# A change to a kernel

A Trainium2 kernel in raw Bass for eight cores. Each change is traced through the code before it is run; then its result is given, and at the end why.

## The inputs

From the reference program:

~~~python
D_MODEL = 1024
BATCH = 8
SEQ = 2048
DEPTH = 1
MEM_LEN = 256
EPS = 1e-6
RET_HEADS = 4
RET_DK = 128
RET_DV = 256
CHUNK = 128
ROPE_BASE = 10000.0
Q_W = RET_HEADS * RET_DK
V_W = RET_HEADS * RET_DV
LRU_WIDTH = 1024
LRU_BLOCKS = 8
LRU_BLOCK = LRU_WIDTH // LRU_BLOCKS
CONV_W = 4
LRU_C = 8.0
IN_W = 2 * Q_W + 2 * V_W + 2 * LRU_WIDTH
N_BRANCH = 2
D_FF = 2816
X_HEADS = 4
X_HD = D_MODEL // X_HEADS
kernel_name = "hybrid_retention_rglru_macaron_xattn"
def setup_inputs(seed: int = 0) -> dict:
    key = jax.random.key(seed)
    ks = iter(jax.random.split(key, 64))
    def nrm(shape, scale):
        return jax.random.normal(next(ks), shape, jnp.float32) * scale
    def gain(shape):
        return 1.0 + nrm(shape, 0.02)
    L, D = DEPTH, D_MODEL
    lam_a = jax.random.uniform(next(ks), (L, LRU_WIDTH), jnp.float32, 0.9, 0.999)
    return {
        "x": nrm((BATCH, SEQ, D), 1.0),
        "mem": nrm((BATCH, MEM_LEN, D), 1.0),
        "ffn1_norm": gain((L, D)),
        "ffn1_w1": nrm((L, D, D_FF), D ** -0.5),
        "ffn1_w3": nrm((L, D, D_FF), D ** -0.5),
        "ffn1_w2": nrm((L, D_FF, D), D_FF ** -0.5),
        "mix_norm": gain((L, D)),
        "w_in": nrm((L, D, IN_W), D ** -0.5),
        "ret_gn": gain((L, V_W)),
        "w_ret_o": nrm((L, V_W, D), V_W ** -0.5),
        "conv_w": nrm((L, CONV_W, LRU_WIDTH), CONV_W ** -0.5),
        "conv_b": nrm((L, LRU_WIDTH), 0.01),
        "w_rgate": nrm((L, LRU_BLOCKS, LRU_BLOCK, LRU_BLOCK), LRU_BLOCK ** -0.5),
        "b_rgate": nrm((L, LRU_WIDTH), 0.01),
        "w_igate": nrm((L, LRU_BLOCKS, LRU_BLOCK, LRU_BLOCK), LRU_BLOCK ** -0.5),
        "b_igate": nrm((L, LRU_WIDTH), 0.01),
        "lru_lambda": jnp.log(lam_a) - jnp.log1p(-lam_a),
        "w_lru_o": nrm((L, LRU_WIDTH, D), LRU_WIDTH ** -0.5),
        "w_branch_gate": nrm((L, D, N_BRANCH * D), D ** -0.5),
        "b_branch_gate": nrm((L, N_BRANCH * D), 0.01),
        "w_out": nrm((L, D, D), D ** -0.5),
        "xattn_norm": gain((L, D)),
        "mem_norm": gain((L, D)),
        "w_xq": nrm((L, D, D), D ** -0.5),
        "w_xk": nrm((L, D, D), D ** -0.5),
        "w_xv": nrm((L, D, D), D ** -0.5),
        "w_xo": nrm((L, D, D), D ** -0.5),
        "ffn2_norm": gain((L, D)),
        "ffn2_w1": nrm((L, D, D_FF), D ** -0.5),
        "ffn2_w3": nrm((L, D, D_FF), D ** -0.5),
        "ffn2_w2": nrm((L, D_FF, D), D_FF ** -0.5),
        "final_norm": gain((D,)),
    }
~~~

## The kernel

This version passes the check below. Parts that the changes do not touch are left out, as marked.

~~~python
import math
import heapq
import contextlib
import numpy as np
import concourse.bass as bass
import concourse.mybir as mybir
from concourse.bass_utils import run_bass_kernel_spmd
F32 = mybir.dt.float32
BF16 = mybir.dt.bfloat16
F16 = mybir.dt.float16
I32 = mybir.dt.int32
AF = mybir.ActivationFunctionType
# ... lines 13 to 31 left out
class H:
    __slots__ = ("name", "lw", "lr", "vb")
    def __init__(self, name="", vb=None):
        self.name = name
        self.vb = vb
        self.lw = None
        self.lr = []
class Op:
    __slots__ = ("eng", "fn", "id", "deps", "cost", "tab", "dma", "succ", "nd", "ready", "fin", "st", "touch",
                 "pos", "marked", "idx", "sem", "semval", "prev", "clock", "key", "tie")
class Banks:
    def __init__(self, prog, keep=1, cap=8):
        self.prog, self.keep, self.cap = prog, keep, cap
        self.tiles = []
    def next(self):
        v = len(self.prog.tiles)
        self.prog.tiles.append(self)
        self.tiles.append(v)
        self.prog.hb.append(H("bank", v))
        return v
class BankAPs:
    def __init__(self, nc, prog):
        self.t = [nc.alloc_psum_tensor("bank%d" % i, [128, 512], F32) for i in range(8)]
# ... lines 55 to 57 left out
class Prog:
    def __init__(self, plan=None):
        self.ops = []
# ... lines 61 to 63 left out
        self.bankmap = plan["bank"] if plan else None
        self.first = set()
        self.tie = None
    def add(self, eng, fn, reads=(), writes=(), cost=0.0, tab=None, dma=0):
        op = Op()
        op.eng, op.fn, op.id, op.cost, op.tab, op.dma = eng, fn, len(self.ops), cost, tab, dma
        deps = {}
        touch = set()
        for h in reads:
            if h.lw is not None:
                deps[h.lw.id] = h.lw
            if h.vb is not None:
                touch.add(h.vb)
                for r in h.lr:
                    if r.eng != eng:
                        deps[r.id] = r
        for h in writes:
            if h.lw is not None:
                deps[h.lw.id] = h.lw
            for r in h.lr:
                deps[r.id] = r
            if h.vb is not None:
                touch.add(h.vb)
# ... lines 87 to 91 left out
        op.deps = list(deps.values())
        op.touch = touch
        op.tie = self.tie
        self.ops.append(op)
        return op
    def schedule(self, plan=None):
        ops = self.ops
        for op in ops:
# ... lines 100 to 102 left out
        for op in ops:
# ... lines 104 to 106 left out
        for op in reversed(ops):
            m = 0.0
            for x in op.succ:
                v = bl[x.id] + lat(op, x.eng)
                if v > m:
                    m = v
            bl[op.id] = m + op.cost + (DMA_LAT if op.dma else 0.0)
            op.key = -bl[op.id]
        for op in ops:
            if op.tie is not None:
                op.key = min(op.key, op.tie.key)
# ... lines 118 to 124 stand in the diff
                if op.dma:
                    op.key = ls[op.id] - (2e9 if op.id in self.first else 1e9)
        nt = len(self.tiles)
        left = [0] * nt
        first = [None] * nt
        for op in ops:
            for v in op.touch:
                left[v] += 1
                if first[v] is None:
# ... lines 134 to 136 left out
        for v in range(nt):
            if first[v] is not None:
                assert first[v].id not in acq
                acq[first[v].id] = v
# ... lines 141 to 153 left out
        def can_take(op):
            v = acq[op.id]
# ... lines 156 to 164 left out
            b = min(free, key=lambda x: (freeat[x], x))
# ... lines 166 to 182 left out
        for op in ops:
# ... lines 184 to 186 left out
        def candidate(e):
            t = tfree[e]
            best = None
            for op in avail[e]:
# ... lines 191 to 198 left out
                elif e == "pe" and op.id in acq:
# ... lines 200 to 204 left out
                k = (st, op.key, op.id)
# ... lines 206 to 208 left out
        n = len(ops)
        stale = set(ENGS)
        while n:
# ... lines 212 to 227 left out
            if op.id in acq:
                v = acq[op.id]
# ... lines 230 to 236 left out
                if prevtile[b] is not None:
                    h = self.hb[prevtile[b]]
                    extra.setdefault(op.id, []).extend(x.id for x in ([h.lw] + h.lr))
# ... lines 240 to 247 left out
            if op.dma:
# ... lines 249 to 252 left out
                if gate is not None:
                    extra.setdefault(op.id, []).append(gate.id)
                w.append(op)
                s2 = max(end, ringfree[e])
                need = op.dma * DMA_NS_PER_B
                end = s2 + need
                for q in DMAQ:
                    if q != e:
                        other = min(need, max(0.0, ringfree[q] - s2))
# ... lines 262 to 288 left out
        self.span = max(op.fin for op in ops)
        self.order = order
        return {"order": {e: [o.id for o in order[e]] for e in ENGS}, "bank": phys, "extra": extra,
                "time": [(o.st, o.fin) for o in ops]}
    def latest(self, plan):
        ops = self.ops
# ... lines 295 to 298 left out
        later = [[] for _ in ops]
        for i, ds in plan["extra"].items():
            if not ops[i].dma:
                for d in ds:
                    later[d].append(i)
        ls = [0.0] * len(ops)
        st = plan["time"]
        span = max(f for _, f in st)
        for op in sorted(ops, key=lambda o: (-st[o.id][0], -o.id)):
            dur = op.cost + op.dma * DMA_NS_PER_B + (DMA_LAT if op.dma else 0.0)
            m = span - dur
            for x in op.succ:
                v = ls[x.id] - lat(op, x.eng) - dur
                if v < m:
                    m = v
            for i in later[op.id]:
                v = ls[i] - lat(op, ops[i].eng) - dur
                if v < m:
                    m = v
            if op.id in nxt:
                v = ls[nxt[op.id]] - op.cost
                if v < m:
                    m = v
            ls[op.id] = m
        return ls
    def apply(self, plan):
        ops = self.ops
        assert len(ops) == len(plan["time"])
        self.order = {e: [ops[i] for i in plan["order"][e]] for e in ENGS}
        for e in ENGS:
            for i, op in enumerate(self.order[e]):
                op.pos = i
        for op, (st, fin) in zip(ops, plan["time"]):
            op.st, op.fin = st, fin
        for i, ds in plan["extra"].items():
            have = {d.id for d in ops[i].deps}
            for d in ds:
                if d not in have:
                    ops[i].deps.append(ops[d])
    def emit(self, nc):
        self.apply(self.plan)
        order = self.order
        for op in self.ops:
# ... lines 342 to 354 left out
        total = len(self.ops)
        n = 0
        while n < total:
            moved = False
            for e in ENGS:
                while ptr[e] < len(order[e]):
                    op = order[e][ptr[e]]
                    if any(d.id not in done for d in op.deps):
# ... lines 363 to 365 left out
                    deps = list(op.deps)
                    if op.dma and op.prev is not None:
                        deps.append(op.prev)
                    deps.sort(key=lambda d: -d.fin)
# ... lines 370 to 388 left out
                    waits[op.id] = wl
# ... lines 390 to 395 left out
                    done.add(op.id)
# ... lines 397 to 407 left out
        with contextlib.ExitStack() as st:
# ... lines 409 to 411 left out
            def run(ename, eng):
                waited = {}
                for op in order[ename]:
                    ws = {}
                    for d in waits[op.id]:
# ... lines 417 to 420 left out
                        if waited.get(id(s), 0) >= v:
                            continue
                        waited[id(s)] = v
                        ws[id(s)] = (s, v)
# ... lines 425 to 439 left out
class View:
    __slots__ = ("ap", "hs")
    def __init__(self, ap, hs):
        self.ap = ap
        self.hs = list(hs)
def esize(dt):
    return 2 if dt in (BF16, F16) else 4
# ... lines 447 to 456 left out
    def buf(self, name, off, dt, n):
        es = esize(dt)
        off = int(round(off))
        assert off % 32 == 0 and off + n * es <= self.kb * 1024, (name, off, n)
        t = self.nc.alloc_sbuf_tensor_at(name, [128, n], dt, offset=self.base + off)
        return Buf(self, t, off, dt, n)
class Buf:
    def __init__(self, ar, t, off, dt, n):
        self.ar, self.t, self.off, self.dt, self.n = ar, t, off, dt, n
    def v(self, start=0, *shape):
        if not shape:
            shape = (self.n - start,)
        n = int(np.prod(shape))
        assert start + n <= self.n
        ap = self.t[:, start:start + n]
        if len(shape) == 2:
            ap = ap.rearrange("p (a b) -> p a b", a=shape[0])
        elif len(shape) == 3:
            ap = ap.rearrange("p (a b c) -> p a b c", a=shape[0], b=shape[1])
        es = esize(self.dt)
        b0 = self.off + start * es
        b1 = b0 + n * es
        return View(ap, self.ar.h[b0 // GRAN:(b1 - 1) // GRAN + 1])
T = 2048
D = 1024
KC = 8
TB = 512
NTB = 4
NM = 22
EPS = 1e-6
MEM = 256
# ... lines 488 to 493 left out
KB = 1024
# ... lines 495 to 511 left out
GKEEP = 1
RWU = 5
TR1 = 14
TR2 = 8
TR3 = 16
PASSES = 3
VERB = 0
GEV = [0, 1, 0, 1]
GCAP = 2
EARLY = 2
GSCHED = [0, 0, 0, 1, 1, 2, 2, 1, 1, 1, 1, 1, 1, 1, 1, 0]
MSCHED = [2, 4, 4, 4, 4] + [0] * 11
KT_DVE = True
# ... lines 525 to 531 stand in the diff
ORDER0 = "x0 r x1 w0 x2 x3 w1 x4 w2 x5 x6 x7 w3 x8 x9 w4 x10 x11 x12 x13 x14 x15"
WIN0 = 3
WAVE = 4
CHUNKS = [4] + [2] * 9
def act_cost(n, nap=0):
    return 120 + 0.9 * n + 93 * nap
def dve_cost(n, f=1.08):
    return 130 + f * n
def pool_cost(n, f=2.13):
    return 170 + f * n
# ... lines 542 to 544 left out
def build(stage=None):
    if stage is None:
        stage = STAGE
    _, P = record(stage, None)
    plan = P.schedule()
    best = P.span, plan
    for _ in range(PASSES):
# ... lines 552 to 556 left out
    P.span, plan = best
    build.prog = P
    nc, P = record(stage, plan)
    P.emit(nc)
    return nc
def record(stage, plan):
    nc = bass.Bass("TRN2", target_bir_lowering=False)
    P = Prog(plan)
    def dram(name, shape, kind="ExternalInput", dt=F32):
        return nc.dram_tensor(name, list(shape), dt, kind=kind).ap()
    x_d = dram("x", [T, D])
    mem_d = dram("mem", [MEM, D])
    w13_d = [dram("f%d_w13" % i, [NM, 128, 2 * KC * 128]) for i in (1, 2)]
    w2_d = [dram("f%d_w2" % i, [NM, 128, D]) for i in (1, 2)]
# ... lines 571 to 584 left out
    park_d = nc.dram_tensor("park", [T, D], F32).ap()
# ... lines 586 to 588 left out
    gate_d = nc.dram_tensor("gate_scr", [KC, 128, 2 * T], F16).ap()
# ... lines 590 to 592 left out
    h_park = [H("park%d" % i) for i in range(16)]
# ... lines 594 to 612 left out
    A = Arena(nc, ARENA_KB)
    banks = BankAPs(nc, P)
    hbk = P.hb
    X = A.buf("X", 0, F32, 16 * D)
    X2 = A.buf("X2", 96 * KB, F32, 8 * D)
    hTb = A.buf("hT", 64 * KB, BF16, NTB * KC * TB)
    hTh = A.buf("hTh", 64 * KB, F16, NTB * KC * TB)
    HID = [A.buf("HID%d" % i, o * KB, BF16, 4 * NM * 128) for i, o in enumerate((0, 22, 96, 118))]
    WS = [A.buf("WS%d" % i, (140 + 7 * i) * KB, F16, 28 * 128) for i in range(NSLOT)]
    WSB = [A.buf("WSB%d" % i, (140 + 7 * i) * KB, BF16, 2 * D) for i in range(NSLOT)]
    W2 = A.buf("W2", 154 * KB, BF16, NM * D)
# ... lines 624 to 629 stand in the diff
            self.hb = [A.buf("%sHB%d" % (name, i), o * KB, dt, D) for i, o in enumerate(offs)]
            self.junk = A.buf(name + "JK", junk * KB, BF16, D)
            self.hc = [A.buf("%sHC%d" % (name, i), o * KB, F16, D) for i, o in enumerate(offs)]
            self.dt = dt
            self.to = to or dt
            self.n = 0
            self.rowbuf = A.buf(name + "ROW", row * KB, F32, D)
    N1 = Norm("n1", (128, 130, 132, 134), 44, BF16, 60, F16)
    NX = Norm("nx", (56, 58), 199, BF16, 60)
    NQ = Norm("nq", (165, 167, 169, 171), 173, BF16, 112)
# ... lines 640 to 652 stand in the diff
    XW = A.buf("XW", 108 * KB, BF16, 2 * D)
    def xt(tt):
        return X.v(tt * D, D)
    def xh(tt, half):
        return X.v(tt * D + half * 512, 512)
    def hT(tb, k):
        return hTb.v((tb * KC + k) * TB, TB)
    def hT_tb(tb, b=None):
        return (b or hTb).v(tb * KC * TB, KC, TB)
    def hhs(tb, half=None):
        if half is None:
            return hTb.v(tb * KC * TB, KC * TB).hs
        return [hTb.v((tb * KC + k) * TB + half * 256, 256).hs[0] for k in range(KC)]
    def mm_group(out_ap, bank, pairs, extra_reads=(), cols=512, start=True, stop=True, skip=False, writes=()):
        def fn(e):
            ins = None
            n = len(pairs)
            for i, (l, r) in enumerate(pairs):
                ins = e.matmul(out_ap, l, r, start=(start and i == 0), stop=(stop and i == n - 1), skip_group_check=skip)
            return ins
        P.add("pe", fn, reads=extra_reads, writes=[hbk[bank]] + list(writes), cost=len(pairs) * mm_cost(cols))
# ... lines 674 to 687 left out
    def dve(fn, reads, writes, n, f=1.08):
        P.add("dve", fn, reads=reads, writes=writes, cost=dve_cost(n, f))
    def pool(fn, reads, writes, cost):
        P.add("pool", fn, reads=reads, writes=writes, cost=cost)
    def sp_dma(out, in_, reads, writes, nbytes):
        P.add("sp", lambda e: e.dma_start(out=out, in_=in_), reads=reads, writes=writes, cost=400, dma=nbytes)
# ... lines 694 to 704 left out
    def load_x(tt, after=()):
        v = x0(tt)
        sp_dma(v.ap, x_d[tt * 128:(tt + 1) * 128, :], list(after), v.hs, 128 * D * 4)
    ROWIDX = {"ffn1_norm": 0, "mix_norm": 1, "xattn_norm": 2, "ffn2_norm": 3, "final_norm": 4, "mem_norm": 5}
    def load_row(name, nb, after=()):
        v = nb.rowbuf.v()
        r = ROWIDX[name]
        sp_dma(v.ap, bass.AP(rows_d.tensor, r * D, [[0, 128], [1, D]]), list(after), v.hs, 128 * D * 4)
# ... lines 713 to 723 left out
    def tiny(out, in0, s1, s2, op0, op1=None):
        dve(lambda e: e.tensor_scalar(out, in0, s1, s2, op0) if op1 is None else e.tensor_scalar(out, in0, s1, s2, op0, op1),
            cst.hs, cst.hs, 1)
    def consts_late(gate):
# ... lines 728 to 733 left out
        sp_dma(pc.ap, prm_d, gate, pc.hs, 128 * NPCOL * 4)
# ... lines 735 to 764 left out
        act(cc(17), cc(16), AF.Exp, cst.hs, cst.hs, 1, tab=S_EXP)
        act(cc(18), cc(17), AF.Ln, cst.hs, cst.hs, 1, tab=S_LN, bias=cc(1), scale=-1.0)
# ... lines 767 to 774 left out
        dve(lambda e: e.tensor_tensor(io_g.ap, io_g.ap, io_h.ap, ALU.subtract), io_g.hs + io_h.hs, io_g.hs, 256)
        dve(lambda e: e.tensor_tensor(io_g.ap, io_g.ap, io_h.ap, ALU.subtract), io_g.hs + io_h.hs, io_g.hs, 256)
        dve(lambda e: e.scalar_tensor_tensor(epsr.ap, io_g.ap, cc(19), io_h.ap, ALU.mult, ALU.add),
            io_g.hs + io_h.hs + cst.hs, epsr.hs, 256)
        for h in range(4):
            lo = cc(1) if h == 0 else cc(10 + h)
            dve(lambda e, lo=lo, h=h: e.tensor_tensor(cc(20 + h), lo, cc(11 + h), ALU.subtract), cst.hs, cst.hs, 1)
            dve(lambda e, h=h: e.tensor_scalar(sel.ap[:, h * 128:(h + 1) * 128], onesb.ap, cc(20 + h), None, ALU.mult),
                onesb.hs + cst.hs, sel.hs, 128)
    def centre_v(h):
        w = WVS.v(0, KC, 256)
        m = WVM.v()
        o = WVB.v(0, KC, 256)
        sp_dma(WVS.v().ap, wv_d[h], [], w.hs, 128 * KC * 256 * 4)
        dve(lambda e: e.tensor_reduce(m.ap, w.ap, mybir.AxisListType.X, ALU.add), w.hs, m.hs, KC * 256)
        dve(lambda e: e.tensor_scalar(m.ap, m.ap, 1.0 / 256.0, None, ALU.mult), m.hs, m.hs, 8)
        mb = bass.AP(m.ap.tensor, m.ap.offset, [list(m.ap.ap[0]), [1, KC], [0, 256]])
        dve(lambda e: e.tensor_tensor(o.ap, w.ap, mb, ALU.subtract), w.hs + m.hs, o.hs, KC * 256)
# ... lines 793 to 799 stand in the diff
                dve(lambda e: e.tensor_scalar(c.ap, a.ap, math.pi, -TWO_PI, ALU.is_gt, ALU.mult), a.hs, c.hs, TB, 0.6)
            else:
                dve(lambda e: e.tensor_scalar(c.ap, a.ap, -math.pi, TWO_PI, ALU.is_lt, ALU.mult), a.hs, c.hs, TB, 0.6)
            dve(lambda e: e.tensor_tensor(a.ap, c.ap, a.ap, ALU.add), a.hs + c.hs, a.hs, TB)
        def clamp():
            dve(lambda e: e.tensor_scalar(a.ap, a.ap, PI_LO, -PI_LO, ALU.min, ALU.max), a.hs, a.hs, TB, 0.6)
        pool(lambda e: e.iota(bi.ap, [[1, TB]], base=tb * TB, channel_multiplier=0), [], b.hs, 1000)
        dve(lambda e: e.tensor_copy(a.ap, bi.ap), b.hs, a.hs, TB, 0.6)
        dve(lambda e: e.tensor_scalar(a.ap, a.ap, cc(4), None, ALU.mult), a.hs + cst.hs, a.hs, TB, 0.6)
        dve(lambda e: e.tensor_scalar(bi.ap, a.ap, 1.0 / TWO_PI, None, ALU.mult), a.hs, b.hs, TB, 0.6)
# ... lines 810 to 815 left out
        act(b.ap, a.ap, AF.Sin, a.hs, b.hs, TB, tab=S_SIN)
        dve(lambda e: e.tensor_scalar(b.ap, b.ap, cc(5), None, ALU.mult), b.hs + cst.hs, b.hs, TB, 0.6)
        sp_dma(rope_d[1][:, tb * TB:(tb + 1) * TB], b.ap, b.hs, [h_rope[1][tb]], 128 * TB * 4)
# ... lines 819 to 821 left out
        act(c.ap, a.ap, AF.Sin, a.hs, c.hs, TB, tab=S_SIN)
        sp_dma(rope_d[0][:, tb * TB:(tb + 1) * TB], c.ap, c.hs, [h_rope[0][tb]], 128 * TB * 4)
# ... lines 824 to 826 left out
        hs = [h_stat[j]]
# ... lines 828 to 832 left out
    def norm_T(nb, src, row, j, dst_ap, dst_hs, bk):
# ... lines 834 to 837 left out
        dve(lambda e: e.scalar_tensor_tensor(hb.ap, src.ap, r, row.ap, ALU.mult, ALU.mult),
            src.hs + rh + row.hs, hb.hs, D)
        if bk is None:
# ... lines 841 to 847 left out
        b = bk.next()
# ... lines 849 to 861 left out
    def norm_x(nb, src, tt, row, bk):
        tb, j = divmod(tt, 4)
        d = hT_tb(tb, hTh if nb.to is F16 else hTb)
        norm_T(nb, src, row, tt, d.ap[:, :, j * 128:(j + 1) * 128], hhs(tb, j // 2), bk)
    out_ops = []
    def final_tile(src, tt, row):
        r, rh = rstd_of(NE, src.ap, src.hs, tt)
        o = OST.v((tt % 2) * D, D)
        dve(lambda e: e.scalar_tensor_tensor(o.ap, src.ap, r, row.ap, ALU.mult, ALU.mult),
            src.hs + rh + row.hs, o.hs, D)
        sp_dma(out_d[tt * 128:(tt + 1) * 128, :], o.ap, o.hs, [h_out], 128 * D * 4)
        out_ops.append(P.ops[-1])
    MORDER = [0, 1, 2] + list(range(11, 16)) + list(range(3, 11)) + list(range(16, 22))
    class FFN:
# ... lines 876 to 880 left out
        def load13(self, after=((), ())):
# ... lines 882 to 886 left out
            for r in range(2):
                v = raw.v(r * D, D)
                wdma(v.ap, w13_d[self.which][m][:, r * D:(r + 1) * D], list(after[r]), v.hs, 128 * D * 4)
# ... lines 890 to 892 left out
            b12, b22, b11, b21 = (s.v(i * 512, 512) for i in (2, 3, 0, 1))
            t2, t3, t4 = (s.v(i * 512, 512) for i in (4, 5, 6))
            self.pend = [(t3, b22, b12), (b12, b12, b11), (t2, b22, b12), (t4, b21, t2)]
# ... lines 896 to 899 left out
        def wsum(self, m, pend=None):
            for d, x, y in pend or self.pend:
                f = (lambda e, d=d, x=x, y=y: e.tensor_tensor(d.ap, x.ap, y.ap, ALU.subtract))
# ... lines 903 to 906 left out
        def load2(self, m):
            v = W2.v(m * D, D)
            wdma(v.ap, w2_d[self.which][m], [], v.hs, 128 * D * 4)
        def sums(self, p):
            a, b = 2 * p, 2 * p + 1
            q = [hTh.v((t * KC + 4 * k) * TB, 4 * TB) for t in (a, b) for k in range(2)]
            s1, s2, s4 = (SUM[p].v(i * 4 * TB, 4 * TB) for i in range(3))
            for d, x, y, op in ((s1, q[2], q[3], ALU.add), (q[2], q[0], q[2], ALU.subtract), (s2, s1, q[0], ALU.subtract),
                                (s4, q[1], s2, ALU.subtract)):
                dve(lambda e, d=d, x=x, y=y, op=op: e.tensor_tensor(d.ap, x.ap, y.ap, op), x.hs + y.hs, d.hs, 4 * TB, 0.55)
        def unit(self, m, p, bk):
            a, b = 2 * p, 2 * p + 1
            s = WS[m % NSLOT]
            def mov(i):
                if i < 0:
                    return [SUM[p].v((-1 - i) * 4 * TB + k * TB, TB) for k in range(4)]
                t, h = divmod(i, 2)
                return [hTh.v(((a + t) * KC + 4 * h + k) * TB, TB) for k in range(4)]
            def prod(bank, w, i, start):
                wv = s.v(w * 512, 4, 128)
                mv = mov(i)
                hs = list(wv.hs)
                for x in mv:
                    hs += x.hs
                mm_group(banks[bank][:, :], bank, [(wv.ap[:, k, :], mv[k].ap) for k in range(4)], hs, start=start, skip=True)
# ... lines 932 to 934 left out
            al, be, ep = bk.next(), bk.next(), bk.next()
            def cp(e):
                act(e.ap, banks[al][:, :], AF.Copy, [hbk[al]], e.hs, TB)
            def addb(e, bank):
                dve(lambda g: g.tensor_tensor(e.ap, banks[bank][:, :], e.ap, ALU.add), [hbk[bank]] + e.hs, e.hs, TB)
            def hid(t):
                f = HID[t].v(0, 4, NM * 128).ap[:, :, m * 128:(m + 1) * 128]
                hs = []
                for j in range(4):
                    hs += HID[t].v(j * NM * 128 + m * 128, 128).hs
                return f, hs
            prod(al, 0, 0, True)
            cp(e1)
            prod(be, 1, 1, True)
            addb(e1, be)
            act(e1.ap, e1.ap, AF.Silu, e1.hs, e1.hs, TB, tab=S_SILU)
            prod(al, 4, -2, False)
            cp(e2)
            prod(ep, 5, 2, True)
            prod(al, 2, -1, False)
            cp(e4)
            addb(e4, ep)
            prod(al, 3, -3, False)
            ha, hha = hid(a)
            bv = banks[al][:, :].rearrange("p (j c) -> p j c", j=4)
            e1v = e1.ap.rearrange("p (j c) -> p j c", j=4)
            dve(lambda g: g.tensor_tensor(ha, bv, e1v, ALU.mult), [hbk[al]] + e1.hs, hha, TB)
            prod(ep, 6, 3, False)
            addb(e2, ep)
            act(e2.ap, e2.ap, AF.Silu, e2.hs, e2.hs, TB, tab=S_SILU)
            hb_, hhb = hid(b)
# ... lines 966 to 968 left out
        def plain(self, m, t, bk):
            s = WS[m % NSLOT]
            u = self.units
            self.units += 1
            e1 = EV[(u % 3) * 3].v()
            b1, b3 = bk.next(), bk.next()
            for r, b in ((0, b1), (1, b3)):
                wv = s.v(r * D, KC, 128)
                for hf in range(2):
                    c = slice(hf * 256, (hf + 1) * 256)
                    mm_group(banks[b][:, c], b, [(wv.ap[:, k, :], hTh.v((t * KC + k) * TB, TB).ap[:, c]) for k in range(KC)],
                             wv.hs + hhs(t, hf), cols=256)
            act(e1.ap, banks[b1][:, :], AF.Silu, [hbk[b1]], e1.hs, TB, tab=S_SILU)
            f = HID[t].v(0, 4, NM * 128).ap[:, :, m * 128:(m + 1) * 128]
            hs = []
            for j in range(4):
                hs += HID[t].v(j * NM * 128 + m * 128, 128).hs
            bv = banks[b3][:, :].rearrange("p (j c) -> p j c", j=4)
            ev = e1.ap.rearrange("p (j c) -> p j c", j=4)
            dve(lambda g: g.tensor_tensor(f, bv, ev, ALU.mult), [hbk[b3]] + e1.hs, hs, TB)
        def up(self, side=()):
            bk = Banks(P, 2)
            side = list(side)
            npl = NPLAIN if self.which == 0 else 0
            for t in range(2):
                for m in range(npl):
                    self.plain(m, t, bk)
            self.sums(0)
            done = [0, 0]
            def go(p):
# ... lines 999 to 1001 left out
                if p or m >= npl:
                    self.unit(m, p, bk)
                done[p] += 1
                if p == 1 and self.n13 < NM:
# ... lines 1006 to 1011 left out
            while done[1] < NM:
                go(1)
                if done[0] < NM:
                    go(0)
            for m in MORDER:
                self.load2(m)
        def down(self, src_d, hsrc, post, side=()):
            bk = Banks(P, 2)
            side = list(side)
            def xload(tt):
                v = XR.v((tt % 3) * D, D)
                sp_dma(v.ap, src_d[tt * 128:(tt + 1) * 128, :], [hsrc[tt]] if hsrc else [], v.hs, 128 * D * 4)
                return v
            def mms(tt, half, b, ms, start, stop):
                tb, j = divmod(tt, 4)
                pairs, hs = [], []
                for m in ms:
                    hd = HID[tb].v(j * NM * 128 + m * 128, 128)
                    w = W2.v(m * D + half * 512, 512)
                    pairs.append((hd.ap, w.ap))
                    hs += hd.hs + w.hs
                mm_group(banks[b][:, :], b, pairs, hs, start=start, stop=stop, skip=True)
            def fin(tt, bs):
                v = xload(tt)
                for half in range(2):
                    xv = XR.v((tt % 3) * D + half * 512, 512)
                    dve(lambda e, b=bs[half], xv=xv: e.scalar_tensor_tensor(xv.ap, banks[b][:, :], 0.5, xv.ap, ALU.mult, ALU.add),
                        [hbk[bs[half]]] + xv.hs, xv.hs, 512)
                post(tt, v)
            bs = [[bk.next(), bk.next()] for _ in range(WAVE)]
            i = 0
            for n in CHUNKS:
                for tt in range(WAVE):
                    for half in range(2):
                        mms(tt, half, bs[tt][half], MORDER[i:i + n], i == 0, i + n == NM)
                i += n
            for tt in range(WAVE):
                fin(tt, bs[tt])
            for tt in range(WAVE, 16):
                bt = [bk.next(), bk.next()]
                for half in range(2):
                    mms(tt, half, bt[half], MORDER, True, True)
                fin(tt, bt)
                if side:
# ... lines 1056 to 1061 stand in the diff
        row = [None]
        mt_all = MT.v(0, KC, MEM)
        def jn(mt):
            def f():
                if mt == 0:
                    row[0] = load_row("mem_norm", NM_, gate)
                s = MST.v(0, D)
                sp_dma(s.ap, mem_d[mt * 128:(mt + 1) * 128, :], gate, s.hs, 128 * D * 4)
                norm_T(NM_, s, row[0], mt, mt_all.ap[:, :, mt * 128:(mt + 1) * 128], mt_all.hs, bk_side)
# ... lines 1071 to 1073 left out
        def jproj(src_d, dst, fp):
            def f():
                b = bk_side.next()
                for j in range(2):
                    fc = 2 * fp + j
                    w = XW.v(j * D, KC, 128)
                    wdma(XW.v(j * D, D).ap, src_d[fc], gate, w.hs, 128 * D * 4)
                    mm_group(banks[b][:, j * 256:(j + 1) * 256], b,
# ... lines 1082 to 1089 left out
        def jM(h):
            def f():
# ... lines 1092 to 1097 left out
                for kp in range(4):
                    b = bk_side.next()
                    for j in range(2):
                        kt = 2 * kp + j
                        xk = [XKT.v((2 * h + e_) * MEM, MEM) for e_ in range(2)]
                        mm_group(banks[b][:, j * 256:(j + 1) * 256], b,
# ... lines 1104 to 1107 left out
                sp_dma(m_dr[:, h * KC * MEM:(h + 1) * KC * MEM], MT.v().ap, MT.v().hs, [h_md[h]], 128 * KC * MEM * 2)
            return f
        def jV(h):
            def f():
# ... lines 1112 to 1116 left out
                for mc in range(2):
                    for half in range(2):
                        b = bk_side.next()
                        xv = [XVT.v((2 * h + e_) * MEM + mc * 128, 128) for e_ in range(2)]
                        mm_group(banks[b][:, :], b,
                                 [(xv[e_].ap, ws[e_].ap[:, half * 512:(half + 1) * 512]) for e_ in range(2)],
                                 ws[0].hs + ws[1].hs + xv[0].hs + xv[1].hs)
                        d = MT.v(mc * D + half * 512, 512)
                        dve(lambda e, b=b, d=d: e.tensor_copy(d.ap, banks[b][:, :]), [hbk[b]], d.hs, 512)
                sp_dma(v_dr[:, h * 2 * D:(h + 1) * 2 * D], MT.v().ap, MT.v().hs, [h_vd[h]], 128 * 2 * D * 2)
# ... lines 1127 to 1162 left out
    def lru_stages():
        bk = Banks(P)
# ... lines 1165 to 1169 left out
        def bufs(u):
            c, hf = divmod(u, 2)
            return c, hf, XC.v((u % 2) * 1024, 1024), TR.v((u % 2) * 1024, 1024)
        def stA(u):
            c, hf, xc, tr = bufs(u)
# ... lines 1175 to 1187 left out
            for j in range(2):
                tb = 2 * hf + j
                b = bk.next()
                mm_group(banks[b][:, :], b, [(w.ap[:, 0, k, :], hT(tb, k).ap) for k in range(KC)], w.hs + hhs(tb))
# ... lines 1192 to 1201 left out
            for gi, (dst, base) in enumerate(((tr, 16), (ti, 24))):
                for j in range(2):
                    b = bk.next()
                    mm_group(banks[b][:, :], b, [(wg.ap[:, gi, :], xcb.ap[:, j * TB:(j + 1) * TB])], xcb.hs + wg.hs)
# ... lines 1206 to 1208 left out
        def stG(u):
            c, hf, xc, tr = bufs(u)
            w = LW.v((c % 2) * LWN, 2, KC, 128)
            for j in range(2):
                tb = 2 * hf + j
                b = bk.next()
                mm_group(banks[b][:, :], b, [(w.ap[:, 1, k, :], hT(tb, k).ap) for k in range(KC)], w.hs + hhs(tb))
                d = GG.v(j * TB, TB)
                act(d.ap, banks[b][:, :], AF.Gelu_apprx_tanh, [hbk[b]], d.hs, TB, tab=S_GELU)
        def stB(u):
            c, hf, xc, tr = bufs(u)
# ... lines 1220 to 1239 left out
    def ret_load(p, after=()):
        v = RW[p]
        for i, src in ((0, wqk_d), (2, wg_d)):
            for q in range(2):
                n = KC * 512 // 2
                wq = v.v(i * KC * 512 + q * n, n)
                wdma(wq.ap, src[p][:, q * n:(q + 1) * n], list(after), wq.hs, 128 * n * 4)
        wq = v.v(KC * 512, KC * 512)
        sp_dma(wq.ap, wvc_d[p], list(after) + [h_wvc[2 * p], h_wvc[2 * p + 1]], wq.hs, 128 * KC * 512 * 2)
    def ret_steps():
        bkp = Banks(P)
        bkm = Banks(P, 2)
        bks = Banks(P)
        sbank = [None]
        bkstate = Banks(P)
        def qk(p, tb):
# ... lines 1256 to 1258 left out
            sp_dma(cs.ap, rope_d[0][:, tb * TB:(tb + 1) * TB], [h_rope[0][tb]], cs.hs, 128 * TB * 4)
            sp_dma(sn.ap, rope_d[1][:, tb * TB:(tb + 1) * TB], [h_rope[1][tb]], sn.hs, 128 * TB * 4)
            for i in range(4):
                b = bkp.next()
                mm_group(banks[b][:, :], b, [(w.ap[:, k, i * 128:(i + 1) * 128], hT(tb, k).ap) for k in range(KC)],
                         w.hs + hhs(tb))
                t1 = T12.v(0, TB)
                t2 = T12.v(TB, TB)
                dve(lambda e, b=b, t1=t1: e.tensor_tensor(t1.ap, banks[b][:, :], cs.ap, ALU.mult), [hbk[b]] + cs.hs, t1.hs, TB)
                dve(lambda e, b=b, t2=t2: e.tensor_tensor(t2.ap[0:64, :], banks[b][64:128, :], sn.ap[64:128, :], ALU.mult),
# ... lines 1269 to 1283 left out
        def block(p, d):
# ... lines 1285 to 1339 left out
            bs = bks.next()
            for h in range(2):
# ... lines 1342 to 1366 left out
                def fsum(e, h=h, sq=sq):
                    so = banks[bs][:, h * 256:(h + 1) * 256]
# ... lines 1369 to 1372 left out
                P.add("pe", fsum, reads=sq.hs + onesb.hs + sel.hs + epsr.hs, writes=[hbk[bs]], cost=3 * mm_cost(256))
# ... lines 1374 to 1384 left out
            act(rs.ap, banks[bs][:, :], AF.Ln, [hbk[bs]], rs.hs, 512, tab=S_LN, scale=1.0 / 256.0)
            act(rs.ap, rs.ap, AF.Exp, rs.hs, rs.hs, 512, tab=S_EXP, scale=-0.5)
            for h in range(2):
# ... lines 1388 to 1391 left out
                rb = bass.AP(rs.ap.tensor, rs.ap.offset + h * 256, [list(rs.ap.ap[0]), [0, 2], [1, 256]])
# ... lines 1393 to 1396 left out
    for i, o in enumerate((56, 16, 96, 24, 32)):
        GSP.append((A.buf("GW%d" % i, o * KB, BF16, 2 * D), A.buf("GU%d" % i, (o + 4) * KB, F16, 4 * TB)))
    def gate_piece():
        bk = Banks(P, GKEEP, GCAP)
        cnt = [0]
        def f(oc, br, place):
# ... lines 1403 to 1408 left out
            for tb in range(NTB):
                b = bk.next()
                mm_group(banks[b][:, :], b, [(w.ap[:, k, :], hT(tb, k).ap) for k in range(KC)], w.hs + hhs(tb))
# ... lines 1412 to 1417 left out
                sp_dma(gate_d[oc][:, o:o + TB], u.ap, u.hs, [h_gd[oc]], 128 * TB * 2)
        return f
    GIN = [A.buf("GIN%d" % i, o * KB, F16, 2 * T) for i, o in enumerate((112, 64, 72, 80))]
    TW = [A.buf("TW%d" % i, o * KB, BF16, 2 * KC * 128) for i, o in enumerate((120, 124, 88, 92, 112, 116))]
# ... lines 1422 to 1424 left out
    MS = A.buf("MS", 186 * KB, BF16, 4 * KC * MEM)
# ... lines 1426 to 1428 left out
    def tail():
        bk = Banks(P)
# ... lines 1431 to 1435 left out
        def load(oc):
# ... lines 1437 to 1439 left out
            sp_dma(g.ap, gate_d[oc], [h_gd[oc]], g.hs, 128 * 2 * T * 2)
# ... lines 1441 to 1443 left out
        for oc in range(KC):
# ... lines 1445 to 1448 left out
            if oc == 4:
                sp_dma(MS.v().ap, m_dr, h_md, MS.v().hs, 128 * 8192 * 2)
            w = tw(oc).v(0, 2, KC, 128)
            for tb in range(NTB):
                ts_ = []
                for br in range(2):
                    by = bk.next()
# ... lines 1456 to 1459 left out
                    mm_group(banks[by][:, :], by, [(w.ap[:, br, k, :], sv[k].ap) for k in range(KC)], w.hs + hs)
# ... lines 1461 to 1472 left out
        row = load_row("xattn_norm", NQ)
        for tt in range(16):
            v = xt(tt)
            sp_dma(v.ap, park_d[tt * 128:(tt + 1) * 128, :], [h_park[tt]], v.hs, 128 * D * 4)
        bko = Banks(P)
        for tt in range(16):
            tb, j = divmod(tt, 4)
            for half in range(2):
                b = bko.next()
                hs = []
                pairs = []
                for k in range(KC):
                    m = mg(tb, k)
                    w = WO.v(k * D + half * 512, 512)
                    pairs.append((m.ap[:, j * 128:(j + 1) * 128], w.ap))
                    hs += m.hs + w.hs
                mm_group(banks[b][:, :], b, pairs, hs)
                xv = xh(tt, half)
                dve(lambda e, b=b, xv=xv: e.scalar_tensor_tensor(xv.ap, banks[b][:, :], 0.5, xv.ap, ALU.mult, ALU.add),
                    [hbk[b]] + xv.hs, xv.hs, 512)
            norm_x(NQ, xt(tt), tt, row, None if tt >= TR2 else bkT)
# ... lines 1494 to 1496 left out
    def xattn(post, pump):
        bks = Banks(P)
        bko = Banks(P)
        ci = [0]
        def scores(tb):
            for h in range(4):
# ... lines 1503 to 1505 left out
                for mc in range(2):
                    b = bks.next()
                    ms = MS.v(h * KC * MEM, KC, MEM)
                    mm_group(banks[b][:, :], b, [(ms.ap[:, k, mc * 128:(mc + 1) * 128], hT(tb, k).ap) for k in range(KC)],
                             ms.hs + hhs(tb))
                    act(pe_.ap[:, mc, :], banks[b][:, :], AF.Exp, [hbk[b]], pe_.hs, TB, tab=S_EXP, scale=1.0 / 16.0)
                b = bks.next()
                mm_group(banks[b][:, :], b, [(onesb.ap, pe_.ap[:, mc, :]) for mc in range(2)], pe_.hs + onesb.hs)
# ... lines 1514 to 1517 left out
                rib = bass.AP(ri.ap.tensor, ri.ap.offset, [list(ri.ap.ap[0]), [0, 2], [1, TB]])
                dve(lambda e, px=px, pe_=pe_, rib=rib: e.tensor_tensor(px.ap, pe_.ap, rib, ALU.mult), pe_.hs + ri.hs, px.hs, 2 * TB)
        def outp(tb):
            for j in range(4):
                tt = tb * 4 + j
                for half in range(2):
                    b = bko.next()
                    pairs = []
                    hs = []
                    for h in range(4):
# ... lines 1528 to 1530 left out
                        for mc in range(2):
                            pairs.append((px.ap[:, mc, j * 128:(j + 1) * 128], vp.ap[:, mc, half * 512:(half + 1) * 512]))
                    mm_group(banks[b][:, :], b, pairs, hs)
                    xv = xh(tt, half)
                    dve(lambda e, b=b, xv=xv: e.tensor_tensor(xv.ap, banks[b][:, :], xv.ap, ALU.add),
                        [hbk[b]] + xv.hs, xv.hs, 512)
                post(tt)
        sp_dma(VP.v().ap, v_dr, h_vd, VP.v().hs, 128 * 8192 * 2)
        scores(0)
        pump(5)
        for tb in range(NTB):
# ... lines 1542 to 1544 left out
    bkT = Banks(P)
# ... lines 1546 to 1548 left out
    for name in ORDER0.split():
        after = landed[-WIN0] if len(landed) >= WIN0 else []
        if name == "r":
            row = load_row("ffn1_norm", N1, after)
            landed.append(list(row.hs))
        elif name[0] == "x":
            load_x(int(name[1:]), after)
            landed.append(list(x0(int(name[1:])).hs))
        else:
            f1.load13((after, after))
            landed.append(list(WS[(f1.n13 - 1) % NSLOT].v(0, 2 * D).hs))
    P.first.update(o.id for o in P.ops if o.dma)
    for tt in range(16):
        norm_x(N1, x0(tt), tt, row, bkT)
    def park(v, tt):
        sp_dma(park_d[tt * 128:(tt + 1) * 128, :], v.ap, v.hs, [h_park[tt]], 128 * D * 4)
    f1.up()
    mixrow = load_row("mix_norm", NX)
    def post1(tt, v):
# ... lines 1568 to 1577 stand in the diff
    qk, gate_, block = ret_steps()
    stA(0)
    stG(0)
    steps = []
    for p in range(2):
        for tb in range(NTB):
            i = p * NTB + tb
            nxt = divmod(i + 1, NTB) if i < 7 else None
            steps.append([lambda p=p, tb=tb: block(p, 2 * tb)])
# ... lines 1587 to 1613 left out
    tail()
    f2 = FFN(1)
    rowf = load_row("ffn2_norm", NF)
    def post2(tt):
        norm_x(NF, xt(tt), tt, rowf, None if tt < TR3 else bkT)
        park(xt(tt), tt)
    def pump(n):
        for i in range(3):
            f2.load13()
# ... lines 1623 to 1629 stand in the diff
            last.deps.append(o)
    return nc, P
def _tile_kf(w, nf):
    d, f = w.shape
    return np.ascontiguousarray(w.reshape(KC, 128, f // nf, nf).transpose(2, 1, 0, 3)).reshape(f // nf, 128, KC * nf)
def pack(inputs):
    g = {k: np.asarray(v, dtype=np.float32) for k, v in inputs.items()}
    sh = {}
    def w(n):
        a = g[n]
        return a[0]
    for i, f in ((1, "ffn1"), (2, "ffn2")):
# ... lines 1642 to 1644 left out
        sh["f%d_w2" % i] = np.ascontiguousarray(w(f + "_w2").reshape(NM, 128, D))
# ... lines 1646 to 1669 left out
def kernel(**inputs):
# ... lines 1671 to 1680 left out
    res = run_bass_kernel_spmd(nc, maps, core_ids=list(range(n)))
    return np.stack([np.asarray(r["out"]) for r in res.results], axis=0).astype(np.float32)
~~~

## The check

Each version is built for the chip and then run in the instruction-level simulator with its race detector on. The run must end, and the outputs must be finite and agree with the reference within bounds. A version can fail by a data race, a semaphore race, a deadlock, NaN or inf, wrong values, a read of memory that it has not written, or a refusal by the build. The simulator fills memory that was never written with NaN and refuses most reads of bytes that still belong to an earlier tile. The race detector takes semaphore waits and drains, with what follows from them, as order. Queue order serves between TensorE's matmuls and transposes, except in the row-tile case below; on another engine it does not order a compute instruction's write after an earlier compute instruction's read, whatever the distance. It also counts as data races, when nothing orders them, two engines on one PSUM bank and 32-partition quadrant, reads included; two matmuls from different row tiles of one tiling mode into one bank and quadrant; and two Pool instructions in which different Q7 cores both read or both write the same 16 partitions, the cores being counted from each operand's start partition. A wait on an engine's compute instruction covers its earlier compute instructions. Most reads of SBUF or PSUM bytes last written under another tensor's name are refused, padding included.

## Change 1, to the kernel above

~~~diff
--- before.py
+++ after.py
@@ -118,7 +118,7 @@
         if JIT:
             rnd = {s: np.random.RandomState(s).rand(len(ops)) for s in set(SEEDS)}
             for op in ops:
-                op.key += JIT * rnd[SEEDS[op.id * len(SEEDS) // len(ops)]][op.id]
+                op.key += JIT * rnd[SEEDS[min(op.id * 40 // 4963, len(SEEDS) - 1)]][op.id]
         if plan is not None:
             ls = self.latest(plan)
             for op in ops:
@@ -525,7 +525,7 @@
 NSLOT = 5
 LEAD = 4
 LEAD2 = 3
-SEEDS = [332, 332, 109, 109, 109, 109, 467, 233, 122, 109, 109, 109, 109, 109, 451, 585, 109, 109, 205, 109, 109, 435, 980, 544, 954, 178, 415, 86, 732, 784, 592, 283, 436, 844, 109, 860, 109, 109, 109, 109]
+SEEDS = [109, 109, 109, 109, 109, 109, 109, 109, 109, 109, 109, 109, 109, 109, 109, 109, 109, 109, 109, 109, 109, 109, 109, 109, 109, 109, 109, 109, 109, 109, 109, 109, 109, 109, 109, 109, 109, 109, 109, 109]
 JIT = 3000.0
 TDVE = 5
 NPLAIN = 5
@@ -624,6 +624,11 @@
     SUM = [A.buf("SUM%d" % i, o * KB, F16, 3 * 4 * TB) for i, o in enumerate((175, 44))]
     EV = [A.buf("EV%d" % i, o * KB, F32, TB) for i, o in enumerate((187, 189, 191, 193, 195, 197, 199, 56, 58))]
     XR = A.buf("XR", 44 * KB, F32, 3 * D)
+    XR4 = A.buf("XR4", 44 * KB, F32, 4 * D)
+    W2H = A.buf("W2H", 154 * KB, F16, NM * D)
+    HIDH = [A.buf("HIDH%d" % i, o * KB, F16, 4 * NM * 128) for i, o in enumerate((0, 22, 96, 118))]
+    DT = [A.buf("DT%d" % i, o * KB, F16, NM // 2 * 512) for i, o in enumerate((64, 75, 140))]
+    DS = [A.buf("DS%d" % i, o * KB, F16, 3 * NM // 2 * 128) for i, o in enumerate((8, 86))]
     OST = A.buf("OST", 0, F32, 2 * D)
     class Norm:
         def __init__(self, name, offs, junk, dt, row, to=None):
@@ -640,13 +645,13 @@
     NF = Norm("nf", (165, 167, 169, 171), 173, BF16, 136, F16)
     NE = Norm("ne", (), 199, BF16, 60)
     NM_ = Norm("nm", (44,), 46, BF16, 116)
-    RT = A.buf("RT", 0, F32, 4 * TB)
+    RT = [A.buf("RT%d" % i, o * KB, F32, TB) for i, o in enumerate((40, 42, 38))]
     IO0 = A.buf("IO0", 136 * KB, I32, 128)
     IOI = A.buf("IOI", 16 * KB, I32, 256)
     IOF = A.buf("IOF", 17 * KB, F32, 3 * 256)
-    WVS = A.buf("WVS", 8 * KB, F32, KC * 256)
-    WVB = A.buf("WVB", 20 * KB, BF16, KC * 256)
-    WVM = A.buf("WVM", 24 * KB, F32, KC)
+    WVS = A.buf("WVS", 140 * KB, F32, KC * 256)
+    WVB = A.buf("WVB", 148 * KB, BF16, KC * 256)
+    WVM = A.buf("WVM", 152 * KB, F32, KC)
     MT = A.buf("MT", 96 * KB, BF16, KC * MEM)
     XKT = A.buf("XKT", 100 * KB, BF16, KC * MEM)
     XVT = A.buf("XVT", 104 * KB, BF16, KC * MEM)
@@ -793,7 +798,7 @@
         dst = wvc_d[h // 2].rearrange("p (k f) -> p k f", k=KC)[:, :, (h % 2) * 256:(h % 2 + 1) * 256]
         sp_dma(dst, o.ap, o.hs, [h_wvc[h]], 128 * KC * 256 * 2)
     def rope_piece(tb):
-        a, b, c = (RT.v(i * TB, TB) for i in range(3))
+        a, b, c = (r.v() for r in RT)
         bi = View(b.ap.bitcast(I32), b.hs)
         def wrap(gt):
             if gt:
@@ -1056,6 +1061,95 @@
                     P.tie = P.ops[-1]
                     side.pop(0)()
                     P.tie = None
+        def down_blocks(self, src_d, hsrc, post):
+            bk = Banks(P, 2)
+            NH = NM // 2
+            KW = NH * 128
+            def xload(tt):
+                v = XR4.v((tt % 4) * D, D)
+                sp_dma(v.ap, src_d[tt * 128:(tt + 1) * 128, :], [hsrc[tt]] if hsrc else [], v.hs, 128 * D * 4)
+                return v
+            def addx(tt, half, bank):
+                xv = XR4.v((tt % 4) * D + half * 512, 512)
+                dve(lambda e: e.scalar_tensor_tensor(xv.ap, banks[bank][:, :], 0.5, xv.ap, ALU.mult, ALU.add),
+                    [hbk[bank]] + xv.hs, xv.hs, 512)
+            def plain(tt, half, b, ms, start, stop):
+                tb, j = divmod(tt, 4)
+                pairs, hs = [], []
+                for m in ms:
+                    hd = HID[tb].v(j * NM * 128 + m * 128, 128)
+                    w = W2.v(m * D + half * 512, 512)
+                    pairs.append((hd.ap, w.ap))
+                    hs += hd.hs + w.hs
+                mm_group(banks[b][:, :], b, pairs, hs, start=start, stop=stop, skip=True)
+            bs = [[bk.next(), bk.next()] for _ in range(WAVE)]
+            i = 0
+            for n in CHUNKS:
+                for tt in range(WAVE):
+                    for half in range(2):
+                        plain(tt, half, bs[tt][half], MORDER[i:i + n], i == 0, i + n == NM)
+                i += n
+            for tt in range(WAVE):
+                v = xload(tt)
+                for half in range(2):
+                    addx(tt, half, bs[tt][half])
+                post(tt, v)
+            def w2(buf, k, m, half):
+                return buf.v((k * NH + m) * D + half * 512, 512)
+            def tt2(d, x, y, op, n):
+                dve(lambda e: e.tensor_tensor(d.ap, x.ap, y.ap, op), x.hs + y.hs, d.hs, n, 0.6)
+            def wide(d, x, n):
+                dve(lambda e: e.tensor_copy(d.ap, x.ap), x.hs, d.hs, n, 0.35)
+            for m in range(NH):
+                b11, b12, b21, b22 = (w2(W2, k, m, h) for k in range(2) for h in range(2))
+                t1, b22h = w2(W2H, 0, m, 1), w2(W2H, 1, m, 1)
+                t2, t3, t4 = (DT[q].v(m * 512, 512) for q in range(3))
+                tt2(t3, b22, b12, ALU.subtract, 512)
+                tt2(t1, b12, b11, ALU.subtract, 512)
+                tt2(t2, b22, t1, ALU.subtract, 512)
+                tt2(t4, b21, t2, ALU.subtract, 512)
+                wide(b22h, b22, 512)
+            def hid(bufs, tt, k):
+                tb, j = divmod(tt, 4)
+                return bufs[tb].v(j * NM * 128 + k * KW, KW)
+            for p in range(WAVE // 2, 8):
+                a, b = 2 * p, 2 * p + 1
+                va, vb = xload(a), xload(b)
+                a11, a12, a21, a22 = hid(HID, a, 0), hid(HID, a, 1), hid(HID, b, 0), hid(HID, b, 1)
+                s3, a22h = hid(HIDH, b, 0), hid(HIDH, b, 1)
+                s1, s2, s4 = (DS[p % 2].v(q * KW, KW) for q in range(3))
+                tt2(s1, a21, a22, ALU.add, KW)
+                tt2(s2, s1, a11, ALU.subtract, KW)
+                tt2(s3, a11, a21, ALU.subtract, KW)
+                tt2(s4, a12, s2, ALU.subtract, KW)
+                wide(a22h, a22, KW)
+                al, be, ep = bk.next(), bk.next(), bk.next()
+                def prod(bank, l, w, start):
+                    hs = list(l.hs)
+                    for x in w:
+                        hs += x.hs
+                    mm_group(banks[bank][:, :], bank, [(l.ap[:, m * 128:(m + 1) * 128], w[m].ap) for m in range(NH)], hs,
+                             start=start, skip=True)
+                def row(buf, k, h):
+                    return [w2(buf, k, m, h) for m in range(NH)]
+                def tq(q):
+                    return [DT[q].v(m * 512, 512) for m in range(NH)]
+                prod(al, a11, row(W2, 0, 0), True)
+                addx(a, 0, al)
+                prod(be, a12, row(W2, 1, 0), True)
+                addx(a, 0, be)
+                prod(al, s2, tq(0), False)
+                addx(b, 0, al)
+                prod(ep, s3, tq(1), True)
+                addx(b, 1, ep)
+                prod(al, s1, row(W2H, 0, 1), False)
+                addx(b, 1, al)
+                prod(ep, a22h, tq(2), False)
+                addx(b, 0, ep)
+                post(b, vb)
+                prod(al, s4, row(W2H, 1, 1), False)
+                addx(a, 1, al)
+                post(a, va)
     bk_side = Banks(P)
     def mem_jobs(gate):
         jobs = []
@@ -1568,10 +1662,10 @@
         norm_x(NX, v, tt, mixrow, None if tt < TR1 else bkT)
         park(v, tt)
     side = [lambda: consts_late([])]
+    for h in range(4):
+        side.append(lambda h=h: centre_v(h))
     for tb in range(NTB):
         side.append(lambda tb=tb: rope_piece(tb))
-    for h in range(4):
-        side.append(lambda h=h: centre_v(h))
     f1.down(x_d, None, post1, side)
     ret_load(0)
     stA, stG, stB = lru_stages()
@@ -1623,7 +1717,7 @@
     xattn(post2, pump)
     f2.up()
     fr = load_row("final_norm", NE)
-    f2.down(park_d, h_park, lambda tt, v: final_tile(v, tt, fr))
+    f2.down_blocks(park_d, h_park, lambda tt, v: final_tile(v, tt, fr))
     last = P.add("sp", None, reads=[], writes=[h_out])
     for o in out_ops:
         if o not in last.deps:
~~~

### Trace

1. The hunks in order.
 - Jitter index in `schedule`: now `min(op.id * 40 // 4963, len(SEEDS) - 1)`.
 - `SEEDS`: forty entries, all 109.
 - New buffers: `XR4` 44-60 KB, `W2H` over `W2`, `HIDH` over `HID`, `DT` at 64, 75 and 140 KB, `DS` at 8 and 86 KB.
 - `RT`: from one buffer at 0 KB to three 2 KB buffers at 40, 42 and 38 KB.
 - `WVS`, `WVB`, `WVM`: moved to 140, 148 and 152 KB.
 - `rope_piece`: takes its views from the list.
 - New `down_blocks`: products over pairs of token tiles, banks `al`, `be`, `ep`.
 - `side`: the four `centre_v` jobs now precede the four `rope_piece` jobs.
 - The second FFN calls `down_blocks`.

2. Seed index. Id 0 gives 0; id 2480 gives 99200 // 4963 = 19; any id past 4962 is held at 39. `rnd` has key 109 with `len(ops)` values, indexed by `op.id`. Only priorities change directly; the data dependencies come from `add`, and `schedule` makes those in `extra` anew.

3. Sizes of the new buffers. `DT` is 22 // 2 * 512 = 5632 fp16 elements, 11264 B = 11 KB: 64-75, 75-86, 140-151. `DS` is 66 // 2 * 128 = 4224 elements, 8448 B = 8.25 KB: 8-16.25 and 86-94.25. `XR4` ends at 60, where the `NE` row starts. `OST` holds 0-8, below `DS[0]`. `HID[2]` starts at 96, past `DS[1]`. `W2` starts at 154, past `DT[2]`. All starts are multiples of 32, and no total grows past an existing end.

4. Does `RT` at 38-44 KB destroy hidden values of the first FFN? `HID[1]` is 22-44 KB, 5632 B per j; tile 7 (j = 3) lies at 38.5-44. `RT` therefore sits mostly on tile 7's operand, with the start of `RT[2]` on tile 6's. Side jobs are popped one per tile from tt = 4: `consts_late` after 4, `centre_v` 0..3 after 5, 6, 7, 8, `rope_piece` 0..3 after 9, 10, 11, 12. The matmuls of tiles 6 and 7 are recorded before the first rope write, so `for r in h.lr: deps[r.id] = r` makes the iota and copies wait for them. The reordering of `side` is what permits this place; with the old order the first rope would have followed tile 5. Nine jobs fit in twelve trips.

5. Does `centre_v` at 140-152 KB hit something live? 140-154 is `WS[0]` and `WS[1]`, whose readers are the units of `f1.up`, all recorded earlier. `W2` begins at 154; `WVM` takes 32 B at 152. `ret_load` and the LRU loads are recorded after `f1.down`. The places of `pc`, `sel`, `epsr` and `cst`, some written by `consts_late` at tt = 4, are in left-out lines. A value surviving from before the first FFN cannot be in 140-154, since `WS` used it. `WVS` is written by DMA, read for the reduce and the subtract; `WVM` and `WVB` are fully written before their reads.

6. `rope_piece`: a, b, c are `RT[0]`, `RT[1]`, `RT[2]`, each 512 fp32. `bi` bitcasts b within the same tensor, so the name stays the same.

7. Is the algebra right? `s1` = a21+a22, `s2` = s1-a11, `s3` = a11-a21, `s4` = a12-s2; `t1` = b12-b11, `t2` = b22-t1, `t3` = b22-b12, `t4` = b21-t2.
 - (a,0) gets a11·b11 from `al` and a12·b21 from `be`: correct.
 - `al` then holds U = a11·b11 + s2·t2. (b,0) gets U, then `ep` = s3·t3 + a22·t4. With t4 = b21-t2 this is U + s3·t3 - a22(t2-b21): the lower left block.
 - (b,1) gets `ep` = s3·t3 alone, then `al` = U + s1·t1: the lower right block.
 - (a,1) gets `al` with s4·b22 added: the upper right block.
 - `tq(0)`, `tq(1)`, `tq(2)` are t2, t3, t4 in the `DT` order. Each `addx` scales by 0.5 and every product is read the intended number of times.

8. Indices. `hid(.., k)` starts at k·1408, covering m = 0..10 or 11..21; `w2(.., k, m, half)` starts at (k·11+m)·1024 + half·512. For k = 1, m = 10 that is row 21, the last. Lhs slices [128,128] and weights [128,512] fill one 2 KiB bank.

9. Are bytes read under the wrong name? For each m, `t3` reads b12 before `t1` replaces it under `W2H`; `t2` and `t3` read b22 before `wide` replaces it. Later reads are `row(W2, 0, 0)` and `row(W2, 1, 0)`, the untouched b11 and b21; `row(W2H, 0, 1)` is t1 and `row(W2H, 1, 1)` is b22h. On the hidden side `s1` reads a21 and a22 first, `s3` then overwrites a21 as `HIDH`, and `wide` overwrites a22. Tiles of a pair are never read again. The wave reads all of `W2` and only `HID[0]`, and is recorded before these writes. `W2` and `W2H` share arena handles, as do `HID` and `HIDH`, so the hazards are seen.

10. In-place DVE steps: `s3` writes exactly the bytes of its second input, `wide` exactly those of its source. The Trainium skill's VectorE page warns about partial overlap in two-port modes, with a shifted source; here input and output coincide element for element with equal widths. Both SBUF inputs start at partition 0, so the quadrant hang does not apply.

11. Dtypes per product: bf16 with bf16 for a11·b11 and a12·b21, fp16 with fp16 for the rest. Activations of order tens and weights near 0.02 stay well inside fp16.

12. PSUM. `prod(al, .., True)` clears its bank, and later calls with `start=False` add. The Trainium skill's PSUM page says such a matmul adds where the bit is set and that a synchronised partial read is allowed. Each `al` bit was set on 128 partitions by 512 columns. The next product on `al` writes `hbk[al]`, hence waits for the `addx` read; `ep` likewise. `al`, `be` and `ep` are separate bank tiles.

13. Can bank holding deadlock? The wave takes eight tiles at its first four weight rows. P1 of pair 2 needs rows 0..10 of `W2`, complete only after sixteen loads of `MORDER`. Afterwards at most six `al` tiles exist, leaving two banks for `be` and `ep`. The body of `can_take` is left out.

14. Row slots: tt % 4 gives 0,1 for pair 2, 2,3 for pair 3, then 0,1. The reload at tt = 8 waits for `final_tile` of tile 4 through `XR4` handles. `DS[p % 2]` reuse waits for matmul reads. `DS[0]` lies in `HID[0]`, read only by the recorded wave. `post(b)` then `post(a)` uses `OST` slots 1 and 0, and all output DMAs join `out_ops`. The closures bind call arguments.

15. Weighing. The riskiest new access is `RT` on tile 7's hidden values; the side order with one pop per tile from tt = 4 closes it. Next is the in-place change to `W2H`, closed by the read order and shared handles. What remains is the unseen placement of constants around 140-154 KB and the bank rule. The forecast is a pass.

Verdict before the run: it passes the check (chance of passing: 83 in 100).

### Result

The version passed the check.

## Why change 1 passed

A near version read memory that it had not written, or went out of bounds:

~~~text
RuntimeError: Attempt to read data for sbuf tensor HID1_48 (id: 24) accessed memory that's potentially conflicting with
  - WVM_136 (line 461, 
~~~

From that version to this one:

~~~diff
--- before.py
+++ after.py
@@ -646,5 +646,5 @@
     NE = Norm("ne", (), 199, BF16, 60)
     NM_ = Norm("nm", (44,), 46, BF16, 116)
-    RT = [A.buf("RT%d" % i, o * KB, F32, TB) for i, o in enumerate((40, 42, 152))]
+    RT = [A.buf("RT%d" % i, o * KB, F32, TB) for i, o in enumerate((40, 42, 38))]
     IO0 = A.buf("IO0", 136 * KB, I32, 128)
     IOI = A.buf("IOI", 16 * KB, I32, 256)
@@ -652,5 +652,5 @@
     WVS = A.buf("WVS", 140 * KB, F32, KC * 256)
     WVB = A.buf("WVB", 148 * KB, BF16, KC * 256)
-    WVM = A.buf("WVM", 39 * KB, F32, KC)
+    WVM = A.buf("WVM", 152 * KB, F32, KC)
     MT = A.buf("MT", 96 * KB, BF16, KC * MEM)
     XKT = A.buf("XKT", 100 * KB, BF16, KC * MEM)
~~~

The easiest place to break is scratch laid over hidden values that `f1.down` has yet to read. `HID[1]` spans 22-44 KB at 5632 B per tile, so tile 7 occupies 38.5-44 KB. Side jobs run one per tile from tile 4: `consts_late`, then `centre_v` 0..3 after tiles 5, 6, 7, 8, then `rope_piece` after 9 to 12.

The near version placed `WVM` at 39 KB, inside tile 7's values. `centre_v` after tiles 5 and 6 wrote it before tile 7's matmuls were even recorded. Shared handles only keep the recorded order, so those matmuls then read bytes last written as `WVM`. The message names exactly that pair, `HID1_48` and `WVM_136`.

The passing line is `WVM = A.buf("WVM", 152 * KB, F32, KC)`: it lies in `WS[1]`, whose reads by `f1.up` are already recorded. `RT` can then take 40, 42 and 38 KB, because the reordered `side` puts the first rope job after tile 9, when tiles 6 and 7 have been recorded, and `for r in h.lr: deps[r.id] = r` makes its writes wait. The deciding rule, that most reads of bytes last written under another name are refused, is the checker's and appears in the message; the layout and order come from the code.

The trace in hindsight. The forecast was right. Step 4 decided it, by placing tile 7 at 38.5-44 KB and counting one side job per tile; step 5 covered the moved `WVM`. Step 10 names only `s3` and `wide` as in-place; `t1`, written over b12, has the same exact coincidence. Step 5 left open the constants' places, step 13 the body of `can_take`, and step 11 guessed the activation range. The pass settles these for this build, its schedule and the test's inputs in the simulator; nothing here was run on a chip.

To carry over. When scratch moves over an operand that a loop consumes tile by tile, compute which tile owns those bytes and check that every side job writing them is recorded after that tile's reads; shared handles preserve the recorded order and cannot correct it.
